# A change to a kernel

A Trainium2 kernel in Tile for eight cores. Each change is traced through the code before it is run; then its result is given, and at the end why.

## The inputs

From the reference program:

~~~python
D_MODEL = 2048
BATCH = 1
SEQ = 256
DEPTH = 2
N_A = DEPTH // 2
N_B = DEPTH - N_A
EXPAND = 2
D_INNER = EXPAND * D_MODEL
SSM_HEAD_DIM = 64
N_SSM_HEADS = D_INNER // SSM_HEAD_DIM
D_STATE = 128
N_GROUPS = 8
HEADS_PER_GROUP = N_SSM_HEADS // N_GROUPS
CONV_W = 4
CONV_DIM = D_INNER + 2 * N_GROUPS * D_STATE
IN_DIM = D_INNER + CONV_DIM + N_SSM_HEADS
CHUNK = 128
DIFF_HEAD_DIM = 64
N_DIFF_HEADS = D_MODEL // (2 * DIFF_HEAD_DIM)
Q_BLOCK = 128
NUM_BUCKETS = 32
MAX_DISTANCE = 128
D_FF = 4 * D_MODEL
NORM_EPS = 1e-6
kernel_name = "yoco_mamba2_diffattn_block"
~~~

The reference program's inputs, by name, type and shape, before any split over the cores:

~~~text
x: bfloat16 [1, 256, 2048]
a_in_proj: bfloat16 [1, 2048, 10304]
a_conv_w: bfloat16 [1, 4, 6144]
a_conv_b: bfloat16 [1, 6144]
a_dt_bias: bfloat16 [1, 64]
a_A_log: bfloat16 [1, 64]
a_D: bfloat16 [1, 64]
a_gate_norm_w: bfloat16 [1, 4096]
a_out_proj: bfloat16 [1, 4096, 2048]
kv_norm_w: bfloat16 [2048]
w_k: bfloat16 [2048, 2048]
w_v: bfloat16 [2048, 2048]
rel_bias: bfloat16 [32, 16]
b_w_q: bfloat16 [1, 2048, 2048]
b_lambda_q1: bfloat16 [1, 64]
b_lambda_k1: bfloat16 [1, 64]
b_lambda_q2: bfloat16 [1, 64]
b_lambda_k2: bfloat16 [1, 64]
b_subln_w: bfloat16 [1, 128]
b_out_proj: bfloat16 [1, 2048, 2048]
norm_pre_mix: bfloat16 [2, 2048]
norm_post_mix: bfloat16 [2, 2048]
norm_pre_mlp: bfloat16 [2, 2048]
norm_post_mlp: bfloat16 [2, 2048]
mlp_w1: bfloat16 [2, 2048, 8192]
mlp_w2: bfloat16 [2, 8192, 2048]
~~~

## The kernel

This version passes the check below. Parts that the changes do not touch are left out, as marked.

~~~python
import math
import ml_dtypes
import numpy as np
import concourse.bass as bass
import concourse.tile as tile
from concourse import mybir
BF = mybir.dt.bfloat16
F32 = mybir.dt.float32
ALU = mybir.AluOpType
ACT = mybir.ActivationFunctionType
AX = mybir.AxisListType
PSUM = bass.MemoryType.PSUM
DRAM = bass.MemoryType.DRAM
G = [list(range(8))]
EIGHT = ("core_a", "core_b", "hbm")
D = 2048
LAMBDA_INIT = 0.8 - 0.6 * math.exp(-0.3)
NEG = -1.0e30
def input_shard_spec():
    return {
        "a_dt_bias": (None, EIGHT),
        "a_A_log": (None, EIGHT),
# ... lines 23 to 33 left out
def _bucket(dist):
    n = np.maximum(dist, 0)
    nf = np.maximum(n, 1).astype(np.float32)
    large = 16 + (np.log(nf / np.float32(16)) / np.float32(math.log(8.0)) * np.float32(16)).astype(np.int32)
    return np.where(n < 16, n, np.minimum(large, 31))
# ... lines 39 to 43 left out
    after = (i[:, None] > i[None, :]).astype(np.float64)
# ... lines 45 to 54 left out
    same = (i[:, None] % 16 == i[None, :] % 16).astype(np.float32) / D
    return pack, np.concatenate([same, np.eye(128, dtype=np.float32), np.ones((128, 128), np.float32)], axis=1)
def kernel(tc, ins, outs):
    nc = tc.nc
    PE, V, S, P = nc.tensor, nc.vector, nc.scalar, nc.gpsimd
    out = outs[0]
    with (
        tc.tile_pool(name="w", bufs=26) as wp,
        tc.tile_pool(name="one", bufs=1) as one,
        tc.tile_pool(name="two", bufs=2) as two,
        tc.tile_pool(name="k1", bufs=12) as k1,
        tc.tile_pool(name="k2", bufs=8) as k2,
        tc.tile_pool(name="acc", bufs=3, space=PSUM) as acc,
        tc.tile_pool(name="zp", bufs=1, space=PSUM) as zp,
        tc.tile_pool(name="aux", bufs=4, space=PSUM) as aux,
        tc.tile_pool(name="dr", bufs=1, space=DRAM) as dr,
        tc.manual_schedule(engines={mybir.EngineType.PE, mybir.EngineType.DVE, mybir.EngineType.Activation, mybir.EngineType.Pool}),
    ):
        x_tok = [two.tile([128, D], BF, name="x_tok", tag="slots") for _ in range(2)]
        x = ins["x"][0]
        rows0 = one.tile([16, 128], BF, name="rows0")
        pk_np, fk_np = _constants()
        pk = one.tile([128, pk_np.shape[1]], BF, name="pk")
        same_t = one.tile([128, 128], F32, name="same_t")
        pk_d = nc.inline_tensor(pk_np, name="pk_c")
        ident, perm, upto, after, spread = (pk[:, 128 * n : 128 * n + 128] for n in range(5))
        hot = pk[0:33, 640:1152]
        same = same_t[:]
        rows = one.tile([128, 128], BF, name="rows")
        V.memset(rows[:], 0.0)
        def vec_rows(ap):
            return ap.rearrange("(j p) -> j p", p=128)
        def x_load(eng, c, h):
            eng.dma_start(out=x_tok[c][:, 1024 * h : 1024 * h + 1024], in_=x[128 * c : 128 * c + 128, 1024 * h : 1024 * h + 1024])
        x_load(nc.sync, 0, 0)
        half = one.tile([128, 8], F32, name="half")
        V.memset(half[:], -0.5)
        warm = one.tile([128, 8], F32, name="warm")
# ... lines 93 to 98 left out
        hp = one.tile([128, 3, 8], BF, name="hp")
# ... lines 100 to 109 left out
        def load(dst, src, window):
            ins_ = nc.sync.dma_start(out=dst, in_=src)
            last_loads.append(ins_)
            if gate_on[0] is not None:
                tc.add_manual_dep(
# ... lines 115 to 119 left out
            if len(last_loads) > window:
                tc.add_manual_dep(
# ... lines 122 to 128 left out
        handed = [None, None, None]
        def wt(shape, src):
            t = wp.tile([128] + shape, BF, tag="wt")
# ... lines 132 to 154 left out
        wdt = one.tile([128, 16, 8], BF, name="wdt")
# ... lines 156 to 180 left out
        post8 = one.tile([8, 4, 256], BF, name="post8")
        lam_in = one.tile([128, 4, 64], BF, name="lam_in")
        relb = one.tile([33, 2], BF, name="relb")
        V.memset(relb[:], 1.0)
        h_own = [one.tile([128, 256], F32, name=f"h_own{c}") for c in range(2)]
        x_own = one.tile([128, 2, 256], BF, name="x_own")
        def col_tiles(ap, rows_, cols, total):
            v = ap.rearrange("(k p) n -> p k n", p=128)
            nk = v.shape[1]
            return {
                (h, n): wt([rows_, cols], v[:, rows_ * h : rows_ * h + rows_, cols * n : cols * n + cols])
                for n in range(total // cols)
                for h in range(nk // rows_)
            }
        tO = col_tiles(ins["a_out_proj"][0], 4, 512, D)
        def wO(k, n):
            return tO[k // 4, n][:, k % 4, :]
        def w1_tiles(l, t, js, hs=(0, 1)):
            v = ins["mlp_w1"][l].rearrange("(k p) n -> p k n", p=128)
            for j in js:
                for h in hs:
                    t[h, j] = wt([8, 256], v[:, 8 * h : 8 * h + 8, 256 * j : 256 * j + 256])
            return lambda kb, n: t[kb // 8, n // 2][:, kb % 8, 128 * (n % 2) : 128 * (n % 2) + 128]
        def w2_tiles(l, t, ns):
            v = ins["mlp_w2"][l].rearrange("(k p) n -> p k n", p=128)
            for n in ns:
                for h in range(2):
                    t[h, n] = wt([4, 512], v[:, 4 * h : 4 * h + 4, 512 * n : 512 * n + 512])
            return lambda k, n: t[k // 4, n][:, k % 4, :]
        w1a, w2a = w1_tiles(0, {}, range(4)), w2_tiles(0, {}, range(4))
        def proj_weights(ap):
            v = ap.rearrange("(k p) n -> p k n", p=128)
            return [wt([8, 256], v[:, 8 * n : 8 * n + 8, :]) for n in range(2)]
        wv = proj_weights(ins["w_v"])
        wk = proj_weights(ins["w_k"])
        wq = proj_weights(ins["b_w_q"][0])
        tO2 = col_tiles(ins["b_out_proj"][0], 2, 1024, D)
        def wo2(k, n):
            return tO2[0, n // 2][:, k, 512 * (n % 2) : 512 * (n % 2) + 512]
        t1b, t2b = {}, {}
        w1_tiles(1, t1b, range(2))
        ones_f = one.tile([128, 128], F32, name="ones_f")
        V.memset(ones_f[:], 1.0)
        pcol = one.tile([128, 128], F32, name="pcol")
        raw = one.tile([128, 6, 259], BF, name="raw")
        V.memset(raw[:, :, 0:3], 0.0)
        def rsqrt(dst, src):
            P.tensor_tensor(dst, src, half[:, 0 : src.shape[1]], ALU.pow)
        def b8(ap, n):
            return ap.unsqueeze(2).broadcast_to([128, 8, n])
        pc_ps = aux.tile([128, 128], BF, tag="aux")
        PE.transpose(pc_ps[:, 0:16], rows0[:], ident[0:16, 0:16])
        V.tensor_copy(pcol[:, 0:16], pc_ps[:, 0:16])
        ident_f = one.tile([128, 128], F32, name="ident_f")
        xsq = two.tile([128, D], BF, name="xsq", tag="send")
        ss_x = one.tile([128, 2], F32, name="ss_x")
        hpf = one.tile([128, 3, 8], F32, name="hpf")
        negA = one.tile([128, 8], F32, name="negA")
        uTh = [two.tile([128, 8, 256], BF, name="uT", tag="every", bufs=4) for _ in range(2)]
        def uT(kb, tok=slice(0, 256)):
            return uTh[kb // 8][:, kb % 8, tok]
        for c in range(2):
            for g in range(4):
                ps = (aux if g % 2 else acc).tile([128, 4, 128], BF, tag="aux" if g % 2 else "acc")
# ... lines 245 to 261 left out
        xps = [(zp if n == 3 else acc).tile([128, 512], F32, name="xps", tag="z" if n == 3 else "acc") for n in range(4)]
        def x_block(n):
            for c in range(2):
                for kb in range(4 * n, 4 * n + 4):
                    for ct in range(4):
                        PE.matmul(
                            xps[ct][:, 128 * c : 128 * c + 128],
                            lhsT=wX[n][:, kb % 4, 128 * ct : 128 * ct + 128],
                            rhs=uT(kb, slice(128 * c, 128 * c + 128)),
                            start=kb == 0 and c == 0,
                            stop=kb == 15 and c == 1,
                        )
        x_block(0)
        x_block(1)
        pc2 = aux.tile([128, 46], BF, tag="aux")
        PE.transpose(pc2[:], rows[64:110, :], ident[64:110, 64:110])
        V.tensor_scalar(ss_x[:], ss_x[:], 1.0 / D, 1e-6, ALU.mult, ALU.add)
        rs_x = one.tile([128, 2], F32, name="rs_x")
        rsqrt(rs_x[:], ss_x[:])
        V.tensor_copy(pcol[:, 80:110], pc2[:, 16:46])
        cdiag = one.tile([128, 24, 128], BF, name="cdiag")
        def make_cdiag(eng, lo, hi):
            eng.tensor_tensor(
                cdiag[:, lo:hi, :],
                ident.unsqueeze(1).broadcast_to([128, hi - lo, 128]),
                pcol[:, 80 + lo : 80 + hi].unsqueeze(2).broadcast_to([128, hi - lo, 128]),
                ALU.mult,
            )
# ... lines 290 to 293 left out
        for c in range(2):
            dg = k1.tile([128, 128], F32, name="dg", tag="k1")
# ... lines 296 to 301 left out
        rs_ps = aux.tile([128, 256], F32, tag="aux")
        for c in range(2):
            PE.matmul(rs_ps[:, 128 * c : 128 * c + 128], lhsT=ones_f[:], rhs=dgs[c][:], start=True, stop=True)
        rs_bc = one.tile([128, 256], F32, name="rs_bc")
        V.tensor_copy(rs_bc[:], rs_ps[:])
        x_block(3)
        xbc = one.tile([128, 6, 256], BF, name="xbc")
        def tap_col(ct, t):
            return 4 * t + ct if ct < 4 else 4 * ct + t
        def conv_raw(ct, ps):
            V.tensor_tensor(raw[:, ct, 3:259], ps[:, 0:256], rs_bc[:], ALU.mult)
        def conv_pe(ct):
            cv = aux.tile([128, 256], F32, tag="aux")
            for t in range(4):
                PE.matmul(cv[:], lhsT=cdiag[:, tap_col(ct, t), :], rhs=raw[:, ct, t : t + 256], start=t == 0, stop=t == 3)
            S.activation(xbc[:, ct, :], cv[:], ACT.Silu, bias=pcol[:, 104 + ct : 105 + ct])
        for ct in range(4):
            conv_raw(ct, xps[ct])
        dt_ps = aux.tile([128, 2, 8], F32, tag="aux")
# ... lines 321 to 323 left out
        dtv = one.tile([128, 2, 8], F32, name="dtv")
        dta = one.tile([128, 2, 8], F32, name="dta")
# ... lines 326 to 331 left out
        av = one.tile([128, 2, 8], F32, name="av")
        ah = one.tile([128, 2, 8], BF, name="ah")
        al = one.tile([128, 2, 8], BF, name="al")
# ... lines 335 to 338 left out
        R = [None] * 4
        def make_R(c, eng):
            for n, a in enumerate((ah, al)):
                r = k2.tile([128, 8, 128], BF, name="R", tag="k2")
                eng.tensor_tensor(r[:], upto.unsqueeze(1).broadcast_to([128, 8, 128]), b8(a[:, c, :], 128), ALU.mult)
                R[2 * c + n] = r
        def decay(c):
            sm = aux.tile([128, 2, 8], F32, tag="aux")
# ... lines 347 to 349 left out
            ecum = two.tile([128, 2, 8], F32, name="ecum")
            E = k2.tile([128, 8, 128], BF, name="E", tag="k2")
            for hf in range(2):
                ps = aux.tile([128, 4, 128], F32, tag="aux")
# ... lines 354 to 358 left out
        def bc_proj(ct, w):
            ps = aux.tile([128, 256], F32, tag="aux")
            for kb in range(16):
                PE.matmul(ps[:], lhsT=w[:, kb, :], rhs=uT(kb), start=kb == 0, stop=kb == 15)
            conv_raw(ct, ps)
        dec = [None, None]
        MT = [None, None]
        cbms = [None, None]
        def cb_mask(c):
            tok = slice(128 * c, 128 * c + 128)
            cbp = aux.tile([128, 128], F32, tag="aux")
            PE.matmul(cbp[:], lhsT=xbc[:, 4, tok], rhs=xbc[:, 5, tok], start=True, stop=True)
            cbm = k1.tile([128, 128], BF, name="cbm", tag="k1")
            V.tensor_tensor(cbm[:], cbp[:], upto, ALU.mult)
            cbms[c] = cbm
        def mask_decay(c, eng):
            mt = k2.tile([128, 8, 128], BF, name="MT", tag="k2")
            eng.tensor_tensor(mt[:], dec[c][1][:], cbms[c][:].unsqueeze(1).broadcast_to([128, 8, 128]), ALU.mult)
            MT[c] = mt
        zps = [None, None]
        def z_block(c, kbs):
            for kb in kbs:
                if kb == 0:
                    zps[c] = (acc, zp)[c].tile([128, 512], F32, name="zps", tag=("acc", "z")[c])
                PE.matmul(
                    zps[c][:],
                    lhsT=uT(kb, slice(128 * c, 128 * c + 128)),
                    rhs=wZ[kb // 4][:, kb % 4, :],
                    start=kb == 0,
                    stop=kb == 15,
                )
        state = one.tile([128, 512], BF, name="state")
        ys = [None, None]
        xds = [None, None]
        def ssd_x(c):
            tok = slice(128 * c, 128 * c + 128)
            xt = aux.tile([128, 8, 64], BF, tag="aux")
            for ct in range(4):
                PE.transpose(xt[:, 2 * ct : 2 * ct + 2, :].rearrange("p a b -> p (a b)"), xbc[:, ct, tok], ident)
            xd = k1.tile([128, 8, 64], BF, name="xd", tag="k1")
            V.tensor_tensor(xd[:], xt[:], b8(dtv[:, c, :], 64), ALU.mult)
            xD = k1.tile([128, 8, 64], BF, name="xD", tag="k1")
            V.tensor_tensor(xD[:], xt[:], b8(hpf[:, 2, :], 64), ALU.mult)
            xds[c] = (xd, xD)
        def ssd_y(c):
            xd, xD = xds[c]
            y = acc.tile([128, 8, 64], F32, name="y", tag="acc")
            for r in range(8):
                PE.matmul(y[:, r, :], lhsT=MT[c][:, r, :], rhs=xd[:, r, :], start=r == 0, stop=r == 7)
            ys[c] = k2.tile([128, 8, 64], F32, name="yy", tag="k2")
            V.tensor_tensor(ys[c][:], y[:], xD[:], ALU.add)
        bts = k1.tile([128, 128], BF, name="bts", tag="k1")
        xw = k1.tile([128, 8, 64], BF, name="xw", tag="k1")
        def state_in():
            bt = aux.tile([128, 128], BF, tag="aux")
            PE.transpose(bt[:], xbc[:, 4, 0:128], ident)
            S.copy(bts[:], bt[:])
            P.tensor_tensor(xw[:], xds[0][0][:], b8(dec[0][0][:, 1, :], 64), ALU.mult)
        def state_mm():
            st = aux.tile([128, 512], F32, tag="aux")
            PE.matmul(st[:], lhsT=bts[:], rhs=xw[:], start=True, stop=True)
            S.copy(state[:], st[:])
        def y_inter():
            yi = aux.tile([128, 8, 64], F32, tag="aux")
            PE.matmul(yi[:], lhsT=xbc[:, 5, 128:256], rhs=state[:], start=True, stop=True)
            yy = k2.tile([128, 8, 64], F32, name="yy", tag="k2")
            V.tensor_tensor(yy[:], yi[:], b8(dec[1][0][:, 0, :], 64), ALU.mult)
            V.tensor_tensor(yy[:], yy[:], ys[1][:], ALU.add)
            ys[1] = yy
        ggs = [None, None]
        def gate(c):
            sz = k2.tile([128, 512], F32, name="sz", tag="k2")
            gg = k1.tile([128, 512], BF, name="gg", tag="k1")
            S.activation(sz[:], zps[c][:], ACT.Silu, scale=rs_x[:, c : c + 1])
            V.tensor_tensor(gg[:], sz[:], ys[c][:].rearrange("p a b -> p (a b)"), ALU.mult)
            ggs[c] = gg
        def param_cols():
            pc3 = aux.tile([128, 128], BF, tag="aux")
            PE.transpose(pc3[:], rows[:], ident)
            V.tensor_copy(pcol[:, 16:80], pc3[:, 16:80])
            V.tensor_copy(pcol[:, 110:114], pc3[:, 110:114])
            V.tensor_scalar(pcol[:, 114:115], pc3[:, 114:115], 1.0 - LAMBDA_INIT, None, ALU.mult)
# ... lines 441 to 470 left out
        wpost = one.tile([128, 4, 256], BF, name="wpost")
        class Exchange:
            def __init__(self, n, pieces=0, split=False):
                self.outs = [two.tile([128, 8, 256], BF, name="every", tag="every", bufs=4)[:] for _ in range(n)]
# ... lines 475 to 479 left out
                if pieces:
                    self.slots = two.tile([128, 8, 256], BF, name="slots", tag="slots")
                    w = 128 // pieces
                    self.outs += [self.slots[w * k : w * k + w, :, :] for k in range(pieces)]
                self.block = tc.collective(
                    replica_groups=G,
                    shared_outs=whole + ([self.slots[:]] if pieces else []),
                    sems=len(self.outs),
                )
                self.cc = self.block.__enter__()
                self.inc = []
            def broadcast(self, src, **how):
                i = len(self.inc)
                self.inc.append(self.cc.remote_dma_broadcast_einops(self.outs[i], src, remote_sem=self.cc.sems[i], **how))
            def gather(self, mine):
                self.broadcast(mine, repeat="R p f -> S p R f")
            def scatter(self, send):
                k, w = len(self.inc) - self.n, D // self.pieces
                self.broadcast(
                    send[:, w * k : w * k + w],
                    rearrange="R (S i) (q f) -> S (q i) R f",
                    sizes=dict(q=8 // self.pieces),
                )
            def wait(self, i):
                self.cc.wait_inc(self.cc.sems[i], self.inc[i], acquire=[self.outs[i]])
                if i == len(self.outs) - 1:
                    self.block.__exit__(None, None, None)
                return self.outs[i]
            def received(self):
                for k in range(self.pieces):
                    self.wait(self.n + k)
                return self.slots
        shared = [None]
        def transposed_psum(src):
            ps = aux.tile([128, 2, 128], BF, tag="aux")
            for b in range(2):
                PE.transpose(ps[:, b, :], src[:, 128 * b : 128 * b + 128], ident)
            return ps
        def weighted(ps, wcol):
            mine = k1.tile([128, 256], BF, name="mine", tag="k1")
            handed[0] = V.tensor_tensor(
                mine[:].rearrange("p (b q i) -> p b q i", b=2, q=8),
                ps[:].rearrange("p b (q i) -> p b q i", q=8),
                pcol[:, wcol : wcol + 16].rearrange("p (q b) -> p b q", b=2).unsqueeze(3).broadcast_to([128, 2, 8, 16]),
                ALU.mult,
            )
            return mine
        epsv = [one.tile([128, 1], F32, name=f"epsv{c}") for c in range(2)]
        hms = [one.tile([128, 1], F32, name=f"hms{c}") for c in range(2)]
        every = [None, None]
        def exchange(c, slots, n, pe_sum, then):
            yield
            ss = two.tile([128, 4], F32, name="ss")
            sq = k1.tile([128, 256], BF, name="sq", tag="k1")
            mw = k1.tile([128, 256], F32, name="mw", tag="k1")
            if pe_sum:
                ms_ = []
                for h in range(2):
                    m = aux.tile([128, 128], F32, name="msum", tag="aux")
                    for r in range(8):
                        handed[1] = PE.matmul(
                            m[:], lhsT=ident, rhs=slots[:, r, 128 * h : 128 * h + 128], start=r == 0, stop=r == 7
                        )
                    ms_.append(m)
                for h in range(2):
                    S.activation(sq[:, 0:128], ms_[h][:], ACT.Square, accum_out=ss[:, 3 * h : 3 * h + 1])
                    V.tensor_tensor(mw[:, 128 * h : 128 * h + 128], ms_[h][:], wpost[:, n, 128 * h : 128 * h + 128], ALU.mult)
            else:
                m = k1.tile([128, 256], F32, name="m", tag="k1")
                V.tensor_reduce(m[:], slots[:].rearrange("p r f -> p f r"), AX.X, ALU.add)
                S.activation(sq[:], m[:], ACT.Square, accum_out=ss[:, 0:1])
                V.tensor_tensor(mw[:], m[:], wpost[:, n, :], ALU.mult)
            if then == "attn":
                yield
                square_mw(mw, ss)
                more_stats(c, mw, ss)
            elif then == "mlp1" and pe_sum:
                square_mw(mw, ss)
            yield
            ag = Exchange(2, 2 if c == 1 else 0) if then == "attn" else Exchange(1, 0, then == "final")
            ncol = 3 if then == "attn" else 1
            ps = aux.tile([128, 3], F32, tag="aux")
            PE.matmul(ps[:, 0:ncol], lhsT=same, rhs=ss[:, 0:ncol], start=True, stop=not pe_sum)
            if pe_sum:
                PE.matmul(ps[:, 0:1], lhsT=same, rhs=ss[:, 3:4], start=False, stop=True)
            ms = two.tile([128, 1], F32, name="ms")
            V.tensor_scalar(ms[:], ps[:, 0:1], epsv[c][:] if n in (1, 3) else 1e-6, None, ALU.add)
            r = two.tile([128, 1], F32, name="rr", bufs=4)
            rsqrt(r[:], ms[:])
            hb = k1.tile([128, 256], BF, name="hb", tag="k1")
            if then == "attn":
# ... lines 571 to 574 left out
                ms2 = two.tile([128, 1], F32, name="ms2")
                V.tensor_scalar(ms2[:], hms[c][:], 0.0, 1e-6, ALU.max, ALU.add)
                r2 = two.tile([128, 1], F32, name="r2")
                rsqrt(r2[:], ms2[:])
                yield
                V.scalar_tensor_tensor(h_own[c][:], mw[:], r[:], h_own[c][:], ALU.mult, ALU.add)
                yield
                V.tensor_scalar(hb[:], h_own[c][:], r2[:], None, ALU.mult)
# ... lines 583 to 590 left out
                if c == 1:
                    shared[0] = ag
                else:
                    ag.wait(1)
                yield
                return
            if then == "mlp1":
                yield
            V.scalar_tensor_tensor(hb[:], mw[:], r[:], h_own[c][:], ALU.mult, ALU.add)
            if then == "final":
                for k in range(2):
                    ag.broadcast(hb[64 * k : 64 * k + 64, :], repeat="R (q i) f -> S (R i) (q f)", sizes=dict(q=4))
                for k in range(2):
                    w = slice(1024 * k, 1024 * k + 1024)
                    nc.sync.dma_start(out=out[0, 128 * c : 128 * c + 128, w], in_=ag.wait(k))
                yield
                return
            yield
            ps = transposed_psum(hb)
            ag.gather(weighted(ps, 16 if then == "mlp0" else 32)[:])
            every[c] = ag.wait(0)
            if then == "mlp1":
                yield
            if not (then == "mlp1" and pe_sum):
                square_mw(mw, ss)
            more_stats(c, mw, ss)
            V.scalar_tensor_tensor(h_own[c][:], mw[:], r[:], h_own[c][:], ALU.mult, ALU.add)
            yield
            ps = aux.tile([128, 3], F32, tag="aux")
            PE.matmul(ps[:, 0:2], lhsT=same, rhs=ss[:, 1:3], start=True, stop=True)
            new_hms(c, pre_hms(c, ps, 0, ms), r)
            V.tensor_scalar(epsv[c][:], hms[c][:], 0.0, 1e-6, ALU.max, ALU.add)
            V.scalar_tensor_tensor(epsv[c][:], epsv[c][:], 1e-6, epsv[c][:], ALU.mult, ALU.mult)
            yield
        def square_mw(mw, ss):
            sq = k1.tile([128, 256], BF, name="sq", tag="k1")
            S.activation(sq[:], mw[:], ACT.Square, accum_out=ss[:, 2:3])
        def more_stats(c, mw, ss):
            hm = k1.tile([128, 256], BF, name="hm", tag="k1")
            V.tensor_tensor_reduce(hm[:], h_own[c][:], mw[:], 2.0, 0.0, ALU.mult, ALU.add, accum_out=ss[:, 1:2])
        def pre_hms(c, ps, col, ms):
            t = two.tile([128, 2], F32, name="hst")
            V.reciprocal(t[:, 1:2], ms[:])
            V.scalar_tensor_tensor(hms[c][:], ps[:, col + 1 : col + 2], t[:, 1:2], hms[c][:], ALU.mult, ALU.add)
            V.tensor_copy(t[:, 0:1], ps[:, col : col + 1])
            return t
        def new_hms(c, t, r):
            V.scalar_tensor_tensor(hms[c][:], t[:, 0:1], r[:], hms[c][:], ALU.mult, ALU.add)
        def ublk(ev, kb):
            b, q = kb % 2, kb // 2
            o = 16 * (8 * b + q)
            return ev[:, :, o : o + 16]
        sends = [None, None]
        def project_out(c, lhs, rhs, scale=None, pieces=1):
            send = two.tile([128, D], BF, name="send", tag="send")
            nk = len(lhs)
            blocks = ((0, 0, 512, S), (1, 0, 512, S if nk == 8 else V), (2, 0, 512, S), (3, 0, 256, S), (3, 256, 512, V))
            for n, lo, hi, eng in blocks:
                ps = acc.tile([128, 512], F32, tag="acc")
                for k in range(nk):
                    PE.matmul(ps[:, lo:hi], lhsT=lhs[k], rhs=rhs(k, n)[:, lo:hi], start=k == 0, stop=k == nk - 1)
                    if k % 2 == 1 and k != nk - 1 and (n < 3 or k % 4 == 3):
                        yield
                dst = send[:, 512 * n + lo : 512 * n + hi]
                if eng is V:
                    last = V.tensor_scalar(dst, ps[:, lo:hi], 1.0 if scale is None else scale, None, ALU.mult)
                else:
                    S.activation(dst, ps[:, lo:hi], ACT.Copy, scale=1.0 if scale is None else scale)
                if n == 1 and pieces == 2:
                    if shared[0] is None:
                        shared[0] = Exchange(0, 2)
                    shared[0].scatter(send)
                if hi == 512 and n == 3:
                    handed[2] = last
                    if shared[0] is None:
                        shared[0] = Exchange(0, 1)
                    shared[0].scatter(send)
# ... lines 668 to 673 left out
        def ssd_gT(c):
            gg = ggs[c]
            gT = k1.tile([128, 4, 128], BF, name="gT", tag="k1")
            for h in range(2):
                gt = acc.tile([128, 2, 128], BF, tag="acc")
                for k in range(2):
                    PE.transpose(gt[:, k, :], gg[:, 256 * h + 128 * k : 256 * h + 128 * k + 128], ident)
                V.tensor_tensor(
                    gT[:, 2 * h : 2 * h + 2, :],
                    gt[:],
                    pcol[:, 110 + 2 * h : 112 + 2 * h].unsqueeze(2).broadcast_to([128, 2, 128]),
                    ALU.mult,
                )
            junk = k1.tile([128, 512], BF, name="junk", tag="k1")
            ss = two.tile([128, 1], F32, name="gss")
            S.activation(junk[:], gg[:], ACT.Square, accum_out=ss[:])
            V.tensor_scalar(ss[:], ss[:], 1.0 / 512, 1e-5, ALU.mult, ALU.add)
            rg = two.tile([128, 1], F32, name="rg")
            rsqrt(rg[:], ss[:])
            gTs[c] = (gT, rg)
        def ssd_out(c):
            gT, rg = gTs[c]
            return project_out(c, [gT[:, k, :] for k in range(4)], wO, rg[:])
        hTs = [None, None]
        def mlp_up(c, w1):
            hT = k2.tile([128, 8, 128], BF, name="hT", tag="k2")
            hTs[c] = hT
            ev = every[c]
            for hf in range(2):
                ps = acc.tile([128, 4, 128], F32, tag="acc")
                for j in range(4):
                    n = 4 * hf + j
                    for kb in range(16):
                        PE.matmul(
                            ps[:, j, :].rearrange("p (a b) -> p a b", a=8),
                            lhsT=w1(kb, n),
                            rhs=ublk(ev, kb),
                            start=kb == 0,
                            stop=kb == 15,
                        )
                        if kb == 7:
                            yield
                    if j < 3:
                        yield
                rl = k1.tile([128, 4, 128], BF, name="rl", tag="k1")
                S.activation(rl[:], ps[:], ACT.Relu)
                V.tensor_tensor(hT[:, 4 * hf : 4 * hf + 4, :], rl[:], rl[:], ALU.mult)
                yield
        def mlp_down(c, w2, pieces=1):
            hT = hTs[c]
            return project_out(c, [hT[:, n, :] for n in range(8)], w2, None, pieces)
        bias_m = one.tile([128, 2, 256], BF, name="bias_m")
        nlam = one.tile([128, 1], F32, name="nlam")
        def post_weights(ns):
            for n in ns:
                ps = aux.tile([128, 256], F32, tag="aux")
                PE.matmul(ps[:], lhsT=spread[0:8, :], rhs=post8[:, n, :], start=True, stop=True)
                S.copy(wpost[:, n, :], ps[:])
        def own_rows():
            st = two.tile([128, 2], F32, name="xst")
            for c in range(2):
                P.tensor_copy(h_own[c][:], x_own[:, c, :])
                sq = k1.tile([128, 256], BF, name="sq", tag="k1")
                S.activation(sq[:], x_own[:, c, :], ACT.Square, accum_out=st[:, c : c + 1])
            return st
        def own_stats(st):
            ps = aux.tile([128, 2], F32, tag="aux")
            PE.matmul(ps[:], lhsT=same, rhs=st[:], start=True, stop=True)
            for c in range(2):
                S.copy(hms[c][:], ps[:, c : c + 1])
        tvs = []
        tbs = []
        def attention_setup():
            for hd in range(2):
                ps = aux.tile([128, 512], F32, tag="aux")
                PE.matmul(ps[:], lhsT=relb[:, hd : hd + 1].broadcast_to([33, 128]), rhs=hot, start=True, stop=True)
                tb = k1.tile([128, 512], BF, name="tb", tag="k1")
                S.copy(tb[:], ps[:])
                tbs.append(tb)
        def attention_setup1():
            for hd in range(2):
                tv = dr.tile([128, 512], BF, name=f"tv{hd}")
                P.dma_start(out=tv[:], in_=tbs[hd][:])
                tvs.append(tv)
        def attention_setup2():
            for hd in range(2):
                t0 = tvs[hd][:]
                P.dma_start(out=bias_m[:, hd, :], in_=bass.AP(t0.tensor, t0.offset + 127, [[511, 128], [1, 256]]))
            lf = one.tile([128, 4, 64], F32, name="lf")
            P.tensor_copy(lf[:], lam_in[:])
            lj = one.tile([128, 64], F32, name="lj")
            ls = one.tile([128, 2], F32, name="ls")
            for n in range(2):
                V.tensor_tensor_reduce(lj[:], lf[:, 2 * n, :], lf[:, 2 * n + 1, :], 1.0, 0.0, ALU.mult, ALU.add, accum_out=ls[:, n : n + 1])
            S.activation(ls[:], ls[:], ACT.Exp)
            V.scalar_tensor_tensor(nlam[:], ls[:, 1:2], -LAMBDA_INIT, ls[:, 0:1], ALU.add, ALU.subtract)
        kT = one.tile([128, 2, 256], BF, name="kT")
        vt = one.tile([128, 2, 256], BF, name="vt")
        qTs = [None, None]
        def attn_proj(c):
            kv, u = every[c]
            tok = slice(128 * c, 128 * c + 128)
            qT = k1.tile([128, 2, 128], BF, name="qT", tag="k1")
            vT = k1.tile([128, 2, 128], BF, name="vT", tag="k1")
            qTs[c] = qT
            for dst, ws, ev, sc in ((kT[:, :, tok], wk, kv, 1.0), (qT[:], wq, u, 0.125), (vT[:], wv, kv, 1.0)):
                ps = acc.tile([128, 2, 128], F32, tag="acc")
                for hd in range(2):
                    for kb in range(16):
                        PE.matmul(
                            ps[:, hd, :].rearrange("p (a b) -> p a b", a=8),
                            lhsT=ws[kb // 8][:, kb % 8, 128 * hd : 128 * hd + 128],
                            rhs=ublk(ev, kb),
                            start=kb == 0,
                            stop=kb == 15,
                        )
                        if kb == 7:
                            yield
                    if hd == 0:
                        yield
                S.activation(dst, ps[:], ACT.Copy, scale=sc)
                yield
            vp = aux.tile([128, 2, 128], BF, tag="aux")
            for hd in range(2):
                PE.transpose(vp[:, hd, :], vT[:, hd, :], ident)
            S.copy(vt[:, c, :], vp[:].rearrange("p a b -> p (a b)"))
            yield
        def attn_core(c):
            qT = qTs[c]
            nk = 128 * (c + 1)
            E = k2.tile([128, 4, 256], BF, name="aE", tag="k2")
            mx = two.tile([128, 4], F32, name="mx")
            sm = two.tile([128, 4], F32, name="asm")
            rc = two.tile([128, 4], F32, name="arc")
            lgs = []
            for cc_ in range(2):
                lg = aux.tile([128, 2, 256], F32, name="lg", tag="aux")
                PE.matmul(lg[:, :, 0:nk], lhsT=ident, rhs=bias_m[:, :, 256 - nk : 256], start=True, stop=False)
                lgs.append(lg)
            yield
            for hd in range(2):
                for cc_ in range(2):
                    pr = slice(64 * cc_, 64 * cc_ + 64)
                    PE.matmul(lgs[cc_][:, hd, 0:nk], lhsT=qT[pr, hd, :], rhs=kT[pr, hd, 0:nk], start=False, stop=hd == 1)
            yield
            def top(cc_):
                V.tensor_reduce(mx[:, 2 * cc_ : 2 * cc_ + 2], lgs[cc_][:, :, 0:nk], AX.X, ALU.max, negate=True)
            def exps(n):
                hd, cc_ = n // 2, n % 2
                m = 2 * cc_ + hd
                S.activation(E[:, n, 0:nk], lgs[cc_][:, hd, 0:nk], ACT.Exp, bias=mx[:, m : m + 1], accum_out=sm[:, n : n + 1])
            top(0)
            if c == 0:
                top(1)
                for n in range(4):
                    exps(n)
            else:
                exps(0)
                exps(2)
                yield
                top(1)
                exps(1)
                exps(3)
            yield
            a1s = []
            def scales(hd):
                V.reciprocal(rc[:, 2 * hd : 2 * hd + 2], sm[:, 2 * hd : 2 * hd + 2])
                yield
                V.tensor_scalar(rc[:, 2 * hd + 1 : 2 * hd + 2], rc[:, 2 * hd + 1 : 2 * hd + 2], nlam[:], None, ALU.mult)
                a1 = k1.tile([128, 256], BF, name="a1", tag="k1")
                if c == 0 and hd == 0:
                    V.tensor_scalar(a1[:, 0:nk], E[:, 2 * hd, 0:nk], rc[:, 2 * hd : 2 * hd + 1], None, ALU.mult)
                else:
                    S.activation(a1[:, 0:nk], E[:, 2 * hd, 0:nk], ACT.Copy, scale=rc[:, 2 * hd : 2 * hd + 1])
                a1s.append(a1)
                yield
            def joined(hd):
                a1 = a1s[hd]
                V.scalar_tensor_tensor(a1[:, 0:nk], E[:, 2 * hd + 1, 0:nk], rc[:, 2 * hd + 1 : 2 * hd + 2], a1[:, 0:nk], ALU.mult, ALU.add)
            yield from scales(0)
            if c == 0:
                joined(0)
                yield
            yield from scales(1)
            if c == 1:
                joined(0)
                yield
            joined(1)
            yield
            o = acc.tile([128, 2, 128], F32, name="o", tag="acc")
            oj = k1.tile([128, 128], BF, name="oj", tag="k1")
            os_ = two.tile([128, 2], F32, name="os_")
            ro = two.tile([128, 2], F32, name="ro")
            on = k1.tile([128, 2, 128], BF, name="on", tag="k1")
            aTs = []
            for hd in range(2):
                tp = aux.tile([128, 2, 128], BF, tag="aux")
                for kc in range(c + 1):
                    PE.transpose(tp[:, kc, :], a1s[hd][:, 128 * kc : 128 * kc + 128], ident)
                aT = k1.tile([128, 2, 128], BF, name="aT", tag="k1")
                S.copy(aT[:, 0 : c + 1, :], tp[:, 0 : c + 1, :])
                aTs.append(aT)
                yield
            for hd in range(2):
                for kc in range(c + 1):
                    PE.matmul(o[:, hd, :], lhsT=aTs[hd][:, kc, :], rhs=vt[:, kc, 128 * hd : 128 * hd + 128], start=kc == 0, stop=kc == c)
            for hd in range(2):
                S.activation(oj[:], o[:, hd, :], ACT.Square, accum_out=os_[:, hd : hd + 1])
            V.tensor_scalar(os_[:], os_[:], 1.0 / 128, 1e-5, ALU.mult, ALU.add)
            rsqrt(ro[:], os_[:])
            oc = k1.tile([128, 2, 128], BF, name="oc", tag="k1")
# ... lines 885 to 889 left out
            tp = aux.tile([128, 2, 128], BF, tag="aux")
            for hd in range(2):
                PE.transpose(tp[:, hd, :], on[:, hd, :], ident)
            oT = k1.tile([128, 2, 128], BF, name="oT", tag="k1")
            S.mul(oT[:], tp[:], pcol[:, 114:115])
# ... lines 895 to 897 left out
        def attn_out(c):
            return project_out(c, [oTs[c][:, hd, :] for hd in range(2)], wo2, None, 2 if c == 0 else 1)
        def weave(main, side=None, plan=(), rest=True):
            plan = list(plan)
            u = 0
            for _ in main:
                u += 1
                while side is not None and plan and plan[0] <= u:
                    plan.pop(0)
                    next(side, None)
            if side is not None and rest:
                for _ in side:
                    pass
        def weave2(main, *sides):
            sides = [(g, list(p)) for g, p in sides]
            u = 0
            for _ in main:
                u += 1
                for g, p in sides:
                    while p and p[0] <= u:
                        p.pop(0)
                        next(g, None)
            for g, _ in sides:
                for _ in g:
                    pass
        def chain(*gens):
            for g in gens:
                yield from g()
        def keep_busy(n, cols=512):
            ps = aux.tile([128, cols], F32, name="busy", tag="aux")
            for _ in range(n):
                PE.matmul(ps[:], lhsT=ident, rhs=raw[:, 4:6, 0:256] if cols == 512 else ident, start=True, stop=True)
        def run(g):
            for _ in g:
                pass
        ssd_gT(0)
        z_block(1, range(4, 8))
        run(ssd_out(0))
        x1 = exchange(0, sends[0], 0, True, "mlp0")
        st = own_rows()
        post_weights((0,))
# ... lines 939 to 947 left out
        attention_setup()
        weave(ssd_out(1), x1, (1,), rest=False)
        own_stats(st)
        def mlp0_setup():
            for n in range(16):
                if n == 0:
                    run(x1)
                if n == 4:
                    attention_setup1()
                if n == 15:
                    attention_setup2()
                yield
        def both(main, side):
            for _ in main:
                next(side, None)
                yield
        def steps(g, n):
            for _ in range(n):
                next(g, None)
        MLP_PLAN = (1, 7, 15, 18, 22)
        MLP_PLAN_A = (1, 7, 7, 13, 13, 13, 13, 14, 18, 18, 18)
        weave(
            both(chain(lambda: mlp_up(0, w1a), lambda: mlp_down(0, w2a)), mlp0_setup()),
            exchange(1, sends[1], 0, False, "mlp0"),
            MLP_PLAN,
        )
        weave(
            chain(lambda: mlp_up(1, w1a), lambda: mlp_down(1, w2a)),
            exchange(0, sends[0], 1, False, "attn"),
            MLP_PLAN_A,
        )
        x2 = exchange(1, sends[1], 1, True, "attn")
        gate_on[0] = handed[2]
        w1_tiles(1, t1b, range(2, 3))
        w1_tiles(1, t1b, range(3, 4), (0,))
        p0 = attn_proj(0)
        steps(p0, 8)
        c0 = attn_core(0)
        steps(c0, 3)
        steps(c0, 2)
        steps(c0, 1)
        steps(c0, 1)
        steps(x2, 2)
        steps(c0, 1)
        steps(x2, 1)
        steps(p0, 4)
        steps(c0, 2)
        steps(x2, 1)
        steps(p0, 1)
        steps(c0, 1)
        steps(x2, 2)
        steps(c0, 1)
        keep_busy(6)
        steps(x2, 2)
        steps(c0, 1)
        steps(x2, 2)
        run(c0)
        run(x2)
        p1 = attn_proj(1)
        run(attn_out(0))
        gate_on[0] = handed[2]
        w1b = w1_tiles(1, t1b, range(3, 4), (1,))
        w2_tiles(1, t2b, range(1))
        x3 = exchange(0, sends[0], 2, True, "mlp1")
        steps(p1, 5)
        steps(x3, 2)
        steps(p1, 1)
        steps(x3, 1)
        steps(p1, 2)
        steps(x3, 1)
        c1 = attn_core(1)
        steps(c1, 1)
        steps(x3, 1)
        steps(c1, 1)
        gate_on[0] = handed[0]
        w2b = w2_tiles(1, t2b, range(1, 4))
        steps(c1, 1)
        steps(p1, 4)
        steps(c1, 1)
        steps(c1, 6)
        run(p1)
        steps(x3, 1)
        def late1():
            yield from c1
            yield from attn_out(1)
        def late2():
            yield from exchange(1, sends[1], 2, False, "mlp1")
        weave2(
            chain(lambda: mlp_up(0, w1b), lambda: mlp_down(0, w2b)),
            (late1(), (3, 4, 6, 9, 10, 11, 12, 13, 14, 14)),
            (x3, (6,)),
            (late2(), (16, 16, 24, 25, 27, 28, 31)),
        )
        weave(
            chain(lambda: mlp_up(1, w1b), lambda: mlp_down(1, w2b, 2)),
            exchange(0, sends[0], 3, False, "final"),
            MLP_PLAN,
        )
        keep_busy(7)
        run(exchange(1, sends[1], 3, True, "final"))
~~~

## The check

Each version is built for the chip and then run in the instruction-level simulator with its race detector on. The run must end, and the outputs must be finite and agree with the reference within bounds. A version can fail by a data race, a semaphore race, a deadlock, NaN or inf, wrong values, a read of memory that it has not written, or a refusal by the build. The simulator fills memory that was never written with NaN and refuses most reads of bytes that still belong to an earlier tile. Tile gives a tile its slot at its first write; tiles of one tag take their slots in the order in which the code first writes them, while other ready work may be reordered; a deadlock over slots is found when the kernel is built.

## Change 1, to the kernel above

~~~diff
--- before.py
+++ after.py
@@ -533,17 +533,15 @@
             sq = k1.tile([128, 256], BF, name="sq", tag="k1")
             mw = k1.tile([128, 256], F32, name="mw", tag="k1")
             if pe_sum:
-                ms_ = []
                 for h in range(2):
+                    cols = slice(128 * h, 128 * h + 128)
                     m = aux.tile([128, 128], F32, name="msum", tag="aux")
                     for r in range(8):
-                        handed[1] = PE.matmul(
-                            m[:], lhsT=ident, rhs=slots[:, r, 128 * h : 128 * h + 128], start=r == 0, stop=r == 7
-                        )
-                    ms_.append(m)
-                for h in range(2):
-                    S.activation(sq[:, 0:128], ms_[h][:], ACT.Square, accum_out=ss[:, 3 * h : 3 * h + 1])
-                    V.tensor_tensor(mw[:, 128 * h : 128 * h + 128], ms_[h][:], wpost[:, n, 128 * h : 128 * h + 128], ALU.mult)
+                        handed[1] = PE.matmul(m[:], lhsT=ident, rhs=slots[:, r, cols], start=r == 0, stop=r == 7)
+                    S.activation(sq[:, 0:128], m[:], ACT.Square, accum_out=ss[:, 3 * h : 3 * h + 1])
+                    V.tensor_tensor(mw[:, cols], m[:], wpost[:, n, cols], ALU.mult)
+                    if h == 0 and then == "attn":
+                        yield
             else:
                 m = k1.tile([128, 256], F32, name="m", tag="k1")
                 V.tensor_reduce(m[:], slots[:].rearrange("p r f -> p f r"), AX.X, ALU.add)
@@ -776,22 +774,30 @@
             qT = k1.tile([128, 2, 128], BF, name="qT", tag="k1")
             vT = k1.tile([128, 2, 128], BF, name="vT", tag="k1")
             qTs[c] = qT
-            for dst, ws, ev, sc in ((kT[:, :, tok], wk, kv, 1.0), (qT[:], wq, u, 0.125), (vT[:], wv, kv, 1.0)):
-                ps = acc.tile([128, 2, 128], F32, tag="acc")
-                for hd in range(2):
-                    for kb in range(16):
-                        PE.matmul(
-                            ps[:, hd, :].rearrange("p (a b) -> p a b", a=8),
-                            lhsT=ws[kb // 8][:, kb % 8, 128 * hd : 128 * hd + 128],
-                            rhs=ublk(ev, kb),
-                            start=kb == 0,
-                            stop=kb == 15,
-                        )
-                        if kb == 7:
-                            yield
-                    if hd == 0:
+            parts = (
+                (kT[:, 0, tok], wk, kv, 0, S),
+                (qT[:, 0, :], wq, u, 0, V),
+                (kT[:, 1, tok], wk, kv, 1, S),
+                (qT[:, 1, :], wq, u, 1, V),
+                (vT[:, 0, :], wv, kv, 0, S),
+                (vT[:, 1, :], wv, kv, 1, S),
+            )
+            for dst, ws, ev, hd, eng in parts:
+                ps = acc.tile([128, 128], F32, tag="acc")
+                for kb in range(16):
+                    PE.matmul(
+                        ps[:].rearrange("p (a b) -> p a b", a=8),
+                        lhsT=ws[kb // 8][:, kb % 8, 128 * hd : 128 * hd + 128],
+                        rhs=ublk(ev, kb),
+                        start=kb == 0,
+                        stop=kb == 15,
+                    )
+                    if kb == 7:
                         yield
-                S.activation(dst, ps[:], ACT.Copy, scale=sc)
+                if eng is V:
+                    V.tensor_scalar(dst, ps[:], 0.125, None, ALU.mult)
+                else:
+                    S.copy(dst, ps[:])
                 yield
             vp = aux.tile([128, 2, 128], BF, tag="aux")
             for hd in range(2):
@@ -805,61 +811,37 @@
             mx = two.tile([128, 4], F32, name="mx")
             sm = two.tile([128, 4], F32, name="asm")
             rc = two.tile([128, 4], F32, name="arc")
-            lgs = []
-            for cc_ in range(2):
+            a1s = []
+            for hd in range(2):
                 lg = aux.tile([128, 2, 256], F32, name="lg", tag="aux")
-                PE.matmul(lg[:, :, 0:nk], lhsT=ident, rhs=bias_m[:, :, 256 - nk : 256], start=True, stop=False)
-                lgs.append(lg)
-            yield
-            for hd in range(2):
+                PE.matmul(
+                    lg[:, :, 0:nk],
+                    lhsT=ident,
+                    rhs=bias_m[:, hd, 256 - nk : 256].unsqueeze(1).broadcast_to([128, 2, nk]),
+                    start=True,
+                    stop=False,
+                )
                 for cc_ in range(2):
                     pr = slice(64 * cc_, 64 * cc_ + 64)
-                    PE.matmul(lgs[cc_][:, hd, 0:nk], lhsT=qT[pr, hd, :], rhs=kT[pr, hd, 0:nk], start=False, stop=hd == 1)
-            yield
-            def top(cc_):
-                V.tensor_reduce(mx[:, 2 * cc_ : 2 * cc_ + 2], lgs[cc_][:, :, 0:nk], AX.X, ALU.max, negate=True)
-            def exps(n):
-                hd, cc_ = n // 2, n % 2
-                m = 2 * cc_ + hd
-                S.activation(E[:, n, 0:nk], lgs[cc_][:, hd, 0:nk], ACT.Exp, bias=mx[:, m : m + 1], accum_out=sm[:, n : n + 1])
-            top(0)
-            if c == 0:
-                top(1)
-                for n in range(4):
-                    exps(n)
-            else:
-                exps(0)
-                exps(2)
-                yield
-                top(1)
-                exps(1)
-                exps(3)
-            yield
-            a1s = []
-            def scales(hd):
-                V.reciprocal(rc[:, 2 * hd : 2 * hd + 2], sm[:, 2 * hd : 2 * hd + 2])
-                yield
+                    PE.matmul(lg[:, cc_, 0:nk], lhsT=qT[pr, hd, :], rhs=kT[pr, hd, 0:nk], start=False, stop=cc_ == 1)
+                yield
+                pair = slice(2 * hd, 2 * hd + 2)
+                V.tensor_reduce(mx[:, pair], lg[:, :, 0:nk], AX.X, ALU.max, negate=True)
+                for cc_ in range(2):
+                    n = 2 * hd + cc_
+                    S.activation(E[:, n, 0:nk], lg[:, cc_, 0:nk], ACT.Exp, bias=mx[:, n : n + 1], accum_out=sm[:, n : n + 1])
+                yield
+                V.reciprocal(rc[:, pair], sm[:, pair])
                 V.tensor_scalar(rc[:, 2 * hd + 1 : 2 * hd + 2], rc[:, 2 * hd + 1 : 2 * hd + 2], nlam[:], None, ALU.mult)
                 a1 = k1.tile([128, 256], BF, name="a1", tag="k1")
                 if c == 0 and hd == 0:
                     V.tensor_scalar(a1[:, 0:nk], E[:, 2 * hd, 0:nk], rc[:, 2 * hd : 2 * hd + 1], None, ALU.mult)
                 else:
                     S.activation(a1[:, 0:nk], E[:, 2 * hd, 0:nk], ACT.Copy, scale=rc[:, 2 * hd : 2 * hd + 1])
+                    yield
+                V.scalar_tensor_tensor(a1[:, 0:nk], E[:, 2 * hd + 1, 0:nk], rc[:, 2 * hd + 1 : 2 * hd + 2], a1[:, 0:nk], ALU.mult, ALU.add)
                 a1s.append(a1)
                 yield
-            def joined(hd):
-                a1 = a1s[hd]
-                V.scalar_tensor_tensor(a1[:, 0:nk], E[:, 2 * hd + 1, 0:nk], rc[:, 2 * hd + 1 : 2 * hd + 2], a1[:, 0:nk], ALU.mult, ALU.add)
-            yield from scales(0)
-            if c == 0:
-                joined(0)
-                yield
-            yield from scales(1)
-            if c == 1:
-                joined(0)
-                yield
-            joined(1)
-            yield
             o = acc.tile([128, 2, 128], F32, name="o", tag="acc")
             oj = k1.tile([128, 128], BF, name="oj", tag="k1")
             os_ = two.tile([128, 2], F32, name="os_")
@@ -972,7 +954,7 @@
             MLP_PLAN,
         )
         weave(
-            chain(lambda: mlp_up(1, w1a), lambda: mlp_down(1, w2a)),
+            chain(lambda: mlp_up(1, w1a), lambda: mlp_down(1, w2a, 2)),
             exchange(0, sends[0], 1, False, "attn"),
             MLP_PLAN_A,
         )
@@ -981,17 +963,22 @@
         w1_tiles(1, t1b, range(2, 3))
         w1_tiles(1, t1b, range(3, 4), (0,))
         p0 = attn_proj(0)
-        steps(p0, 8)
         c0 = attn_core(0)
-        steps(c0, 3)
-        steps(c0, 2)
+        steps(p0, 5)
         steps(c0, 1)
+        steps(p0, 1)
+        steps(c0, 1)
+        steps(p0, 2)
         steps(c0, 1)
         steps(x2, 2)
         steps(c0, 1)
+        steps(c0, 1)
         steps(x2, 1)
+        steps(c0, 1)
+        steps(x2, 1)
+        steps(c0, 1)
         steps(p0, 4)
-        steps(c0, 2)
+        steps(c0, 1)
         steps(x2, 1)
         steps(p0, 1)
         steps(c0, 1)
@@ -1009,22 +996,26 @@
         w1b = w1_tiles(1, t1b, range(3, 4), (1,))
         w2_tiles(1, t2b, range(1))
         x3 = exchange(0, sends[0], 2, True, "mlp1")
-        steps(p1, 5)
+        steps(p1, 4)
         steps(x3, 2)
         steps(p1, 1)
         steps(x3, 1)
-        steps(p1, 2)
-        steps(x3, 1)
         c1 = attn_core(1)
         steps(c1, 1)
+        steps(p1, 1)
+        steps(c1, 1)
         steps(x3, 1)
-        steps(c1, 1)
+        steps(p1, 1)
+        steps(x3, 1)
         gate_on[0] = handed[0]
         w2b = w2_tiles(1, t2b, range(1, 4))
+        steps(p1, 1)
         steps(c1, 1)
-        steps(p1, 4)
+        steps(p1, 2)
+        steps(c1, 2)
         steps(c1, 1)
-        steps(c1, 6)
+        steps(p1, 2)
+        steps(c1, 2)
         run(p1)
         steps(x3, 1)
         def late1():
~~~

### Trace

1. The diff, hunk by hunk.
- `exchange`, `pe_sum` branch: each `msum` tile (tag `aux`) is summed and read in the same `h` pass. A yield is added after `h == 0` for `"attn"`.
- `attn_proj`: six parts, each with its own `acc` tile `[128, 128]`. `qT` is now written by `V` and the others by `S`.
- `attn_core`: one `lg` bank (tag `aux`) per head `hd`, holding both halves `cc_`. Previously there was one bank per `cc_`. Softmax runs head by head, and `mx` is indexed by `n`.
- `mlp_down(1, w2a, 2)`: the scatter goes out in two pieces.
- Step plans for `p0`, `c0`, `x2`, `p1`, `c1`, `x3`.

2. `msum`: does the yield leave `mw` or `ss` partly written when read? For `x2`, next 1 reaches the opening yield and next 2 sums `h=0`, then writes `ss[:, 0:1]` and `mw[:, 0:128]`. Next 3 sums `h=1` and writes `ss[:, 3:4]` and `mw[:, 128:256]`. Next 4 runs `square_mw`, the first reader of the whole of `mw`. Next 5 builds `Exchange(2, 2)`. The new plan gives `x2` the counts 2, 1, 1, 1, 2, 2, 2 and then `run(x2)`, against 2, 1, 1, 2, 2, 2 before. The one extra next is the one new yield.

3. `attn_proj`: yields per part are two (`kb == 7`, and after the eviction), so 12, plus one after `vt`, 13. Evictions fall on nexts 2 (`k0`), 4 (`q0`), 6 (`k1`), 8 (`q1`), 10, 12 (`v`), and 13 writes `vt`. `p0` gets 5+1+2+4+1 = 13. `V.tensor_scalar(dst, ps[:], 0.125, None, ALU.mult)` has one PSUM input and an SBUF bf16 output, which the engine may do. The scale matches the old 0.125. A tile is 512 bytes in a 2 KiB bank, one group after another.

4. `c0` against `p0`: is anything read before it is written?
- `c0` next 1 (logits of head 0) follows `p0` next 5; `kT[:, 0]` and `qT[:, 0]` were evicted at 2 and 4.
- `c0` next 4 (logits of head 1) follows `p0` next 8, where `q1` is evicted; `k1` was evicted at 6.
- For `c=0, hd=0` no yield follows `a1`, so nexts 2 and 3 are the exponentials and the joined `a1`. Nexts 5, 6 and 7 are the exponentials, `a1` and its join for head 1. Nexts 8 and 9 make the `aT` tiles.
- Next 10 reads `vt[:, 0]`, after `p0` next 13.

Every read has its writer earlier in code.

5. `c1` against `p1`: next 1 comes after `p1` next 5. Nexts 2, 3 and 4 finish head 0, next 5 does the logits of head 1 after `p1` next 10, and nexts 6 to 8 finish it. `run(p1)` writes `vt[:, 1]` before `late1` reads it. `x3` has 5 nexts before `gate_on[0] = handed[0]`; its fifth next is the one calling `weighted`, so the gate names the same instruction as before.

6. Softmax indices: `mx[:, pair]` receives two maxima in `cc_` order, at `2*hd + cc_ = n`, and `S.activation` uses `mx[:, n : n + 1]`. `sm` and `rc` use the same `n`, and the second half is scaled by `nlam`. The bias is `bias_m[:, hd, ...]` repeated over `cc_`, the same values each half had before. The broadcast operand is `[128, 2, nk]`, at most 512 columns, into one bank of `2*256*4` = 2048 bytes. The numbers are right if the matmuls land in order.

7. Accumulation in `lg`: the bias matmul has `start=True` and covers both halves, so the written bits of columns `0:nk` are set in each half. The two following matmuls have `start=False` and add. `stop=cc_ == 1` has no observable effect by the Trainium skill's PSUM page. No clear of another open group occurs.

8. Do the two adding matmuls share a bank from different row tiles? The lines are `pr = slice(64 * cc_, 64 * cc_ + 64)` and `PE.matmul(lg[:, cc_, 0:nk], lhsT=qT[pr, hd, :], rhs=kT[pr, hd, 0:nk], ...)`.
- `cc_ = 0`: contraction over partitions 0..63, row tile at 0, output bytes 0..`4*nk` of the bank, all 128 partitions.
- `cc_ = 1`: contraction over partitions 64..127, row tile at 64, output from byte 1024 of the same bank, all four quadrants.

They are adjacent in the `PE` queue with no instruction between them. In the earlier code the first went to `lgs[0]` and the second to `lgs[1]`, two tiles and therefore two banks.

9. Is there an order between them? The Trainium skill's TensorE page states that matmuls start and end in program order, but matmuls on different row groups run concurrently, about 4 ns apart. At `nk = 128` the columns stream for at least 53 ns, and at 256 for longer, so the writes overlap. The PSUM page states that different row tiles cannot access one bank at the same time and that software must synchronise them; two such writes of one tiling mode into one bank and quadrant raise `PSUM_COLLISION`. Tile gives two TensorE instructions within a tensor queue order only, which does not cover row tiles. No line adds a semaphore or a manual dependency, and `manual_schedule` fixes issue order only. The bias matmul uses all 128 rows and stands before the pair, not between. The conflict is met at `c0` next 1, and again for each head of both chunks.

10. `mlp_down(1, w2a, 2)`: `Exchange(0, 2)` opens at `n == 1`, with `scatter` sending columns 0..1023 to slot partitions 0..63 and later 1024..2047 to 64..127. `q = 4` and 16 rows per core give 64 partitions per piece, the layout `q = 8` gave in one piece. `mlp_up` yields 16 times, and `MLP_PLAN_A` ends at 18, in block `n = 0`, so the eleven planned nexts of `exchange(0, ..., "attn")` precede the opening. Lines 583 to 590 and 668 to 673 and part of `Exchange.__init__` are left out, so the full yield count and the receive call are not confirmed.

11. Slots of `aux` (4 banks): an `lg` is read by `tensor_reduce` and the exponentials on the very next `c0` or `c1` step, and `msum` tiles are now read at once. At most two or three are live, so no slot cycle shows.

12. Weighing: data flow, indices and step plans hold on the printed lines. The single fault is in `attn_core`: two concurrent matmuls from row tiles 0 and 64 write one PSUM bank with nothing ordering them. It occurs on every schedule, since `PE` order is fixed. The values might still come out finite, so the forecast is that the race detector reports a PSUM bank conflict at the first head of `attn_core(0)`.

Verdict before the run: it fails with a data race (chance of passing: 14 in 100).

### Result

The version failed with a data race.

~~~text
concourse.bass_interp.WorkerRaceCondition: Worker process crashed during simulation: 1 (exit code 1), 2 (exit code 1), 3 (exit code 1), 4 (exit code 1), 5 (exit code 1), 6 (exit code 1), 7 (exit code 1), 8 (exit code 1)
Worker 1 raised bass_rust.PsumBankConflict: PSUM bank conflict (core 0): PE WRITE(lg_1551) and the earlier PE WRITE(lg_1551) both use PSUM bank 6, partitions 0-31, and nothing orders them: the earlier instruction is PE instruction #1573 and engine PE is only synchronized with PE instructions through #1553. PSUM collision: two Tensor Engine matmuls from different row tiles (stationary operands at SBUF partitions 0 and 64, tiling mode 64x128) write the same PSUM bank quadrant (partitions 0-127 and 0-127) without ordering. The PE array runs different row tiles of one tiling mode concurrently; on  [cut]
Prior Instruction I-1553 :  PE Matmult wait:S[Activation_88]>=73 out=[dt.float32@lg_1551_set:[[512, 128], [1, 128]]] in=[dt.bfloat16@kT_780_set:[[512, 64], [1, 128]], dt.bfloat16@qT_1500_set:[[256, 64], [1, 128]]] start_tensor_calc=False stop_tensor_calc=False tile_size=(64, 128) tile_position=(0, 0) ldweights=False  layer=timed_kernel
Current Instruction I-1554 :  PE Matmult out=[dt.float32@lg_1551_set+256:[[512, 128], [1, 128]]] in=[dt.bfloat16@kT_780_set+32768:[[512, 64], [1, 128]], dt.bfloat16@qT_1500_set+16384:[[256, 64], [1, 128]]] start_tensor_calc=False stop_tensor_calc=True tile_size=(64, 128) tile_position=(64, 0) ldweights=False  update:S[PE_88]+=11 layer=timed_kernel
Prior Instruction Traceback:
File "kernel.py", line 968, in kernel
steps(c0, 1)
File "kernel.py", line 948, in steps
next(g, None)
File "kernel.py", line 826, in attn_core
PE.matmul(lg[:, cc_, 0:nk], lhsT=qT[pr, hd, :], rhs=kT[pr, hd, 0:nk], start=False, stop=cc_ == 1)
~~~

## Trying a fix

Steps 8 and 9 found this fault. The message's I-1553 and I-1554 are the `cc_ = 0` and `cc_ = 1` matmuls, tile positions (0, 0) and (64, 0), both writing `lg_1551` in bank 6. Each half needs its own bank, while heads stay separate.

~~~diff
--- before.py
+++ after.py
@@ -814,21 +814,20 @@
             a1s = []
             for hd in range(2):
-                lg = aux.tile([128, 2, 256], F32, name="lg", tag="aux")
-                PE.matmul(
-                    lg[:, :, 0:nk],
-                    lhsT=ident,
-                    rhs=bias_m[:, hd, 256 - nk : 256].unsqueeze(1).broadcast_to([128, 2, nk]),
-                    start=True,
-                    stop=False,
-                )
+                lgs = []
+                for cc_ in range(2):
+                    lg = aux.tile([128, 256], F32, name="lg", tag="aux")
+                    PE.matmul(lg[:, 0:nk], lhsT=ident, rhs=bias_m[:, hd, 256 - nk : 256], start=True, stop=False)
+                    lgs.append(lg)
                 for cc_ in range(2):
                     pr = slice(64 * cc_, 64 * cc_ + 64)
-                    PE.matmul(lg[:, cc_, 0:nk], lhsT=qT[pr, hd, :], rhs=kT[pr, hd, 0:nk], start=False, stop=cc_ == 1)
+                    PE.matmul(lgs[cc_][:, 0:nk], lhsT=qT[pr, hd, :], rhs=kT[pr, hd, 0:nk], start=False, stop=True)
                 yield
                 pair = slice(2 * hd, 2 * hd + 2)
-                V.tensor_reduce(mx[:, pair], lg[:, :, 0:nk], AX.X, ALU.max, negate=True)
                 for cc_ in range(2):
                     n = 2 * hd + cc_
-                    S.activation(E[:, n, 0:nk], lg[:, cc_, 0:nk], ACT.Exp, bias=mx[:, n : n + 1], accum_out=sm[:, n : n + 1])
+                    V.tensor_reduce(mx[:, n : n + 1], lgs[cc_][:, 0:nk], AX.X, ALU.max, negate=True)
+                for cc_ in range(2):
+                    n = 2 * hd + cc_
+                    S.activation(E[:, n, 0:nk], lgs[cc_][:, 0:nk], ACT.Exp, bias=mx[:, n : n + 1], accum_out=sm[:, n : n + 1])
                 yield
                 V.reciprocal(rc[:, pair], sm[:, pair])
~~~

Two live `aux` tiles never share a bank, so the row tiles at 0 and 64 write different banks, as in the passing kernel. Each head now holds two of the four `aux` slots, and both are read at the next attention step; between the two steps only `attn_proj` runs, up to `vT`, and takes no `aux` tile. What remains is mainly a second fault in the two-piece scatter or the new plans, part of which rests on left-out lines. Chance of passing: 85 in 100.

The patched version passed the check.

The patch cures the fault: the run, in the simulator and not on a chip, confirms that each half in its own `aux` tile clears the conflict. Heads stay separate. It gives up the single `lg` bank per head, the broadcast bias matmul and the one `tensor_reduce` over both halves. In the forecast, "between the two steps only `attn_proj` runs" holds for head 0; for head 1 nothing runs between them.

## Why change 1 failed

The deciding rule is in the Trainium skill's PSUM page: different row tiles may not write one bank quadrant at the same time, and software must order them. Before the change, `lgs[cc_]` gave each row tile its own bank. The fault would count on a chip too: that page measured error 1004 for such writes at 4 or more fp32 columns per matmul, and here there are 128. This kernel on a chip: not run.

The trace in hindsight. The forecast was right, and steps 8 and 9 decided it. The 13 nexts of `p0`, the 5 of `x3` before the gate and the 16 yields of `mlp_up` recount correctly. Step 9's "`manual_schedule` fixes issue order only" agrees with the message: I-1554 is printed with no wait, and nothing orders the two. Step 10 rested on left-out lines, as it said; the patched version keeps the two-piece scatter and passes, which settles that doubt for the simulator only.

To carry over. When a change regroups matmul outputs, list for each PSUM bank the start partitions and tiling modes of the matmuls that write it: two row tiles of one tiling mode, such as partitions 0 and 64 in mode 64x128, in one bank quadrant need separate banks or an explicit ordering, because queue order on the Tensor Engine does not separate them.
